# A change to a kernel

A Trainium2 kernel in Tile for eight cores. Each change is traced through the code before it is run; then its result is given, and at the end why.

## The inputs

From the reference program:

~~~python
D_MODEL = 1024
BATCH = 1
SEQ = 512
DEPTH = 1
HEAD_DIM = 64
SSD_HEADS = 16
SSD_GROUPS = 2
SSD_STATE = 128
SSD_CONV = 4
SSD_CHUNK = 128
SSD_WIDTH = SSD_HEADS * HEAD_DIM
SSD_BC_WIDTH = SSD_GROUPS * SSD_STATE
SSD_XBC_WIDTH = SSD_WIDTH + 2 * SSD_BC_WIDTH
FOX_HEADS = 16
FOX_WIDTH = FOX_HEADS * HEAD_DIM
Q_BLOCK = 128
MIX_WIDTH = SSD_WIDTH + FOX_WIDTH
D_FF = 2816
FFN_CONV = 3
NORM_EPS = 1e-6
Z_END = SSD_WIDTH
XBC_END = Z_END + SSD_XBC_WIDTH
DT_END = XBC_END + SSD_HEADS
Q_END = DT_END + FOX_WIDTH
K_END = Q_END + FOX_WIDTH
V_END = K_END + FOX_WIDTH
IN_COLS = V_END + FOX_HEADS
kernel_name = 'hybrid_ssd_fox_convffn_layer'
_drawn_inputs = setup_float32
def setup_float32(seed: int = 0) -> dict:
    key = jax.random.key(0)
    ks = jax.random.split(key, 20)
    L = DEPTH
    def nrm(k, shape, scale):
        return jax.random.normal(k, shape, jnp.float32) * scale
    def gain(k, n):
        return 1.0 + 0.02 * jax.random.normal(k, (L, n), jnp.float32)
    dt = jnp.exp(jax.random.uniform(ks[5], (L, SSD_HEADS), jnp.float32, math.log(1e-3), math.log(1e-1)))
    dt_bias = dt + jnp.log(-jnp.expm1(-dt))
    return {
        'x': nrm(ks[0], (BATCH, SEQ, D_MODEL), 1.0),
        'norm_mix_w': gain(ks[1], D_MODEL),
        'w_in': nrm(ks[2], (L, D_MODEL, IN_COLS), D_MODEL ** -0.5),
        'ssd_conv_w': nrm(ks[3], (L, SSD_CONV, SSD_XBC_WIDTH), SSD_CONV ** -0.5),
        'ssd_conv_b': nrm(ks[4], (L, SSD_XBC_WIDTH), 0.02),
        'ssd_dt_bias': dt_bias,
        'ssd_a_log': jnp.log(jax.random.uniform(ks[6], (L, SSD_HEADS), jnp.float32, 1.0, 16.0)),
        'ssd_d': 1.0 + 0.1 * jax.random.normal(ks[7], (L, SSD_HEADS), jnp.float32),
        'ssd_norm_w': gain(ks[8], SSD_WIDTH),
        'fox_f_bias': jax.random.uniform(ks[9], (L, FOX_HEADS), jnp.float32, 2.0, 5.0),
        'fox_q_norm_w': gain(ks[10], HEAD_DIM),
        'fox_k_norm_w': gain(ks[11], HEAD_DIM),
        'w_out': nrm(ks[12], (L, MIX_WIDTH, D_MODEL), MIX_WIDTH ** -0.5),
        'norm_ffn_w': gain(ks[13], D_MODEL),
        'w_up': nrm(ks[14], (L, D_MODEL, 2 * D_FF), D_MODEL ** -0.5),
        'ffn_conv_w': nrm(ks[15], (L, FFN_CONV, 2 * D_FF), FFN_CONV ** -0.5),
        'ffn_conv_b': nrm(ks[16], (L, 2 * D_FF), 0.02),
        'w_down': nrm(ks[17], (L, D_FF, D_MODEL), D_FF ** -0.5),
    }
def setup_float32(seed=0):
    import zlib
    import numpy as np
    out = dict(_drawn_inputs(seed))
    spreads = {}
    factors = {'norm_mix_w': 2.676,
     'ssd_conv_b': 3.407,
     'ssd_norm_w': 4.867,
     'fox_q_norm_w': 8.0,
     'fox_k_norm_w': 8.0,
     'norm_ffn_w': 4.27,
     'ffn_conv_b': 4.466,
     'ssd_d': 22.612}
    for name, (base, spread) in spreads.items():
        noise = np.random.default_rng([zlib.crc32(name.encode()), seed]).standard_normal(out[name].shape)
        drawn = base * np.exp(spread * noise) if base else spread * noise
        out[name] = jnp.asarray(drawn.astype(out[name].dtype))
    for name, factor in factors.items():
        out[name] = (out[name] * factor).astype(out[name].dtype)
    return out
def setup_inputs():
    return {k: jnp.asarray(v).astype(jnp.bfloat16) for k, v in setup_float32(0).items()}
~~~

## The kernel

This version passes the check below. Parts that the changes do not touch are left out, as marked.

~~~python
import concourse.bass as bass
import concourse.tile as tile
from concourse import mybir
BF = mybir.dt.bfloat16
F32 = mybir.dt.float32
F16 = mybir.dt.float16
ALU = mybir.AluOpType
ACT = mybir.ActivationFunctionType
AX = mybir.AxisListType
EPS = 1e-6
ALL = ("core_a", "core_b", "hbm")
PROJ = {"z": 0, "x": 1024, "q": 2576, "k": 3600, "v": 4624}
# ... lines 13 to 22 left out
def kernel(tc, ins, outs):
    nc = tc.nc
    G = [list(range(8))]
    sy, ve, sc, gp, pe = nc.sync, nc.vector, nc.scalar, nc.gpsimd, nc.tensor
    sb = tc.sbuf_pool(name="sb", bufs=1)
    psp = tc.psum_pool(name="ps", bufs=8)
    wk = tc.sbuf_pool(name="wk", bufs=2)
    wk3 = tc.sbuf_pool(name="wk3", bufs=4)
    with sb as sb, psp as psp, wk as wk, wk3 as wk3:
        def T(shape, dt, name, tag=None):
            return sb.tile(shape, dt, name=name, tag=tag or name)
        def PS(shape=(128, 512), dt=F32):
            return psp.tile(list(shape), dt, name="ps", tag="ps")
# ... lines 36 to 41 left out
        x_in = ins["x"][0]
        xs = T([128, 4, 1024], BF, "xs", "big0")
        for i in range(4):
            sy.dma_start(out=xs[:, i, :], in_=x_in[i * 128:(i + 1) * 128, :])
        nc.scalar.preload_act_table_set("natural_log_exp_and_others")
        pid = sy.partition_id()
        grp = pid // 4
        win = ins["w_in"][0]
        stgA = T([8, 128], BF, "stgA")
        stg = T([14, 128], BF, "stg")
        sc.dma_start(out=stgA[:], in_=ins["norm_mix_w"][0].rearrange("(k p) -> k p", p=128))
        small = T([128, 8], BF, "small")
        sc.dma_start(out=small[:, 0:2], in_=ins["ssd_dt_bias"][0].partition_broadcast(128))
        sc.dma_start(out=small[:, 2:4], in_=ins["fox_f_bias"][0].partition_broadcast(128))
        sc.dma_start(out=small[:, 4:6], in_=ins["ssd_a_log"][0].partition_broadcast(128))
        ident = T([128, 128], BF, "ident")
        gp.memset(ident[:], 1.0)
        gp.affine_select(out=ident[:], in_=ident[:], compare_op=ALU.is_equal, fill=0.0, base=0, pattern=[[-1, 128]], channel_multiplier=1)
        idh = T([128, 128], F16, "idh")
        gp.tensor_copy(out=idh[:], in_=ident[:])
        epsT = T([128, 1], F32, "epsT")
        gp.memset(epsT[:], EPS)
        gp.dma_start(out=small[:, 6:8], in_=ins["ssd_d"][0].partition_broadcast(128))
        for n, nm in ((12, "fox_q_norm_w"), (13, "fox_k_norm_w")):
            gp.dma_start(out=stg[n:n + 1, :].rearrange("a (h c) -> a h c", h=2), in_=ins[nm][0:1, :].unsqueeze(1).broadcast_to([1, 2, 64]))
        gp.dma_start(out=stg[0:8, :], in_=ins["ssd_norm_w"][0].rearrange("(k p) -> k p", p=128))
        gp.dma_start(out=stg[8:12, :], in_=ins["norm_ffn_w"][0].rearrange("(k p) -> k p", p=128))
        def wcols(col, n):
            return win[:, bass.ds(col, n)].rearrange("(k p) c -> p k c", p=128)
        wv = T([128, 8, 132], BF, "wv")
        sy.dma_start(out=wv[:, :, 0:128], in_=wcols(pid * 128 + 4624, 128))
        sy.dma_start(out=wv[:, :, 128:130], in_=wcols(pid * 2 + 2560, 2))
        sy.dma_start(out=wv[:, :, 130:132], in_=wcols(pid * 2 + 5648, 2))
        wt = {}
        def loadw(nm, col, n=128):
            wt[nm] = T([128, 8, n], BF, "w" + nm)
            sy.dma_start(out=wt[nm][:], in_=wcols(col, n))
        stc = T([8, 2, 128], BF, "stc")
        gp.memset(stc[:], 0.0)
# ... lines 81 to 93 stand in the diff
        for u in range(2):
            sy.dma_start(out=stf[4 * u:4 * u + 3, :], in_=ins["ffn_conv_w"][0][:, bass.ds(pid * 352 + u * 2816, 352)])
            sy.dma_start(out=stf[4 * u + 3:4 * u + 4, :], in_=ins["ffn_conv_b"][:, bass.ds(pid * 352 + u * 2816, 352)])
        wo = T([128, 16, 512], BF, "wo")
        for i in range(2):
            sy.dma_start(out=wo[:, i * 8:(i + 1) * 8, :], in_=ins["w_out"][0][i * 1024:(i + 1) * 1024, :].rearrange("(k p) c -> p k c", p=128))
        blk = pid // 2
        half = pid % 2
# ... lines 102 to 114 stand in the diff
                sy.dma_start(out=w[:], in_=ins["w_down"][0].rearrange("(r q) c -> q r c", q=352)[o:o + m])
        idf = T([128, 128], F32, "idf")
        gp.tensor_copy(out=idf[:], in_=ident[:])
        oneT = T([128, 1], F32, "oneT")
        gp.memset(oneT[:], 1.0)
        dAt = T([128, 4, 128], F32, "dAt")
        gp.memset(dAt[:], 0.0)
        ones_sc = T([128, 512], F32, "ones_sc")
        gp.memset(ones_sc[:], 1.0)
        onesr = T([128, 512], BF, "onesr")
        gp.memset(onesr[:], 1.0)
        def lnexp(out, in_, tmp, bias, scale=1.0):
            sc.activation(out=tmp, in_=in_, func=ACT.Ln, bias=bias, scale=scale)
            sc.activation(out=out, in_=tmp, func=ACT.Exp, scale=-0.5)
        mcol = T([128, 128], BF, "mcol")
        gp.memset(mcol[:], 0.0)
        gp.affine_select(out=mcol[:], in_=mcol[:], compare_op=ALU.is_ge, fill=-1e30, base=0, pattern=[[1, 128]], channel_multiplier=-1)
        selc = T([128, 4], F32, "selc")
        gp.tensor_tensor(out=selc[:], in0=idf[:, 0:4], in1=idf[:, 64:68], op=ALU.add)
        gp.tensor_tensor(out=selc[:], in0=selc[:], in1=idf[:, 96:100], op=ALU.add)
        gp.tensor_scalar(out=selc[:, 2:4], in0=selc[:, 2:4], scalar1=-1.0, scalar2=0.0, op0=ALU.mult, op1=ALU.add)
        sel = T([128, 4, 128], BF, "sel")
        gp.tensor_copy(out=sel[:], in_=selc[:].unsqueeze(2).broadcast_to([128, 4, 128]))
        blk64 = T([128, 128], BF, "blk64")
        gp.memset(blk64[:], 0.0)
        gp.memset(blk64[0:64, 0:64], 1.0 / 64)
        gp.memset(blk64[64:128, 64:128], 1.0 / 64)
        mrow = T([128, 128], BF, "mrow")
        gp.memset(mrow[:], 0.0)
        gp.affine_select(out=mrow[:], in_=mrow[:], compare_op=ALU.is_ge, fill=-1e30, base=0, pattern=[[-1, 128]], channel_multiplier=1)
        onesb = T([128, 128], BF, "onesb")
        gp.memset(onesb[:], 1.0)
        ones512 = T([128, 128], BF, "ones512")
        gp.memset(ones512[:], 1.0 / 512)
        MS = tc.manual_schedule(engines={mybir.EngineType.PE, mybir.EngineType.Activation, mybir.EngineType.DVE, mybir.EngineType.SP})
        with MS:
            hT = T([128, 8, 512], F16, "hT")
            ss = T([128, 4], F32, "ss")
            xn = T([128, 4, 1024], F16, "xn", "big1")
            rstd = T([128, 4], F32, "rstd")
            lns = T([128, 4], F32, "lns")
            tps = [PS((128, 2, 512), F16) for _ in range(4)]
            coef = T([128, 4], F32, "coef")
            ve.memset(coef[:, 2:4], -1.0)
            smf = T([128, 8], F32, "smf")
            pA = T([128, 8], F32, "pA")
            def sumsq(i):
                sq = wk.tile([128, 1024], BF, name="sqx", tag="sqx")
                if i % 2 == 0:
                    sc.activation(out=sq[:], in_=xs[:, i, :], func=ACT.Square, accum_out=ss[:, i:i + 1])
                else:
                    ve.scalar_tensor_tensor(out=sq[:], in0=xs[:, i, :], scalar=1.0, in1=xs[:, i, :], op0=ALU.mult, op1=ALU.mult, accum_out=ss[:, i:i + 1])
            def rs(i):
                lnexp(rstd[:, i:i + 1], ss[:, i:i + 1], lns[:, i:i + 1], epsT[:], 1.0 / 1024)
            def norm_t(i):
                ve.tensor_scalar(out=xn[:, i, :], in0=xs[:, i, :], scalar1=rstd[:, i:i + 1], scalar2=None, op0=ALU.mult)
                for k in range(8):
                    pe.transpose(tps[k // 2][:, k % 2, i * 128:(i + 1) * 128], xn[:, i, k * 128:(k + 1) * 128], idh[:])
            def evac(k, lo, hi, on_dve):
                if on_dve:
                    ve.tensor_scalar(out=hT[:, k, lo:hi], in0=tps[k // 2][:, k % 2, lo:hi], scalar1=pA[:, k:k + 1], scalar2=None, op0=ALU.mult)
                else:
                    sc.activation(out=hT[:, k, lo:hi], in_=tps[k // 2][:, k % 2, lo:hi], func=ACT.Copy, scale=pA[:, k:k + 1])
            keep_warm(10)
            sumsq(1)
            sumsq(0)
            rs(0)
            norm_t(0)
            keep_warm(1)
            rs(1)
            sumsq(3)
            sumsq(2)
            norm_t(1)
            keep_warm(2, 256)
            pst = PS((128, 8), BF)
            pe.transpose(pst[:], stgA[:], ident[0:8, 0:8])
            ve.tensor_copy(out=pA[:], in_=pst[:])
            rs(2)
            rs(3)
            norm_t(2)
            norm_t(3)
            keep_warm(1)
            ve.tensor_copy(out=smf[:], in_=small[:])
# ... lines 198 to 203 stand in the diff
            for k in range(8):
                for i in range(4):
# ... lines 206 to 323 stand in the diff
            ve.scalar_tensor_tensor(out=au[:], in0=u4f, scalar=-1.0, in1=u4f, op0=ALU.mult, op1=ALU.max)
            eu = T([128, 16], F32, "eu")
            sc.activation(out=eu[:], in_=au[:], func=ACT.Exp, scale=-1.0)
            sc.activation(out=eu[:], in_=eu[:], func=ACT.Ln, bias=oneT[:])
            ve.tensor_scalar(out=coef[:, 0:2], in0=coef[:, 0:2], scalar1=-1.0, scalar2=None, op0=ALU.mult)
            sp = T([128, 4, 4], F32, "sp")
# ... lines 330 to 524 stand in the diff
            gsq = wk.tile([128, 8, 128], BF, name="gsq", tag="sqx")
            ve.tensor_tensor(out=gsq[:], in0=ssdR[:], in1=ssdR[:], op=ALU.mult)
            gpz = PS((128, 2, 128))
            for g in range(2):
                for r in range(4):
                    pe.matmul(gpz[:, g, :], lhsT=ones512[:], rhs=gsq[:, 4 * g + r, :], start=(r == 0), stop=(r == 3))
            gl = T([128, 2, 128], F32, "gl")
            gr = T([128, 2, 128], BF, "gr")
            lnexp(gr[:], gpz[:], gl[:], epsT[:])
            ssdN = T([128, 8, 128], BF, "ssdN")
            for g in range(2):
                ve.tensor_tensor(out=ssdN[:, 4 * g:4 * g + 4, :], in0=ssdR[:, 4 * g:4 * g + 4, :], in1=gr[:, g, :].unsqueeze(1).broadcast_to([128, 4, 128]), op=ALU.mult)
            keep_warm(3)
            x1f = T([128, 4, 128], F32, "x1f")
            pay = T([128, 4, 128], BF, "pay")
            xsq = T([128, 4, 128], BF, "xsq")
            xga = T([128, 2, 8, 2, 128], BF, "xga", "big1")
            xg = [xga[:, n] for n in range(2)]
            po = [PS((128, 2, 128)) for _ in range(2)]
            ssl = T([128, 128], F32, "ssl")
            def ag(n):
                with tc.collective(replica_groups=G, shared_outs=[xg[n]], sems=1, stream=f"c{n}") as cc:
                    inc = cc.remote_dma_broadcast_einops(xg[n].rearrange("p r t f -> p r (t f)"), pay[:, 2 * n:2 * n + 2, :].rearrange("p t f -> p (t f)"), remote_sem=cc.sems[0], repeat="R p f -> S p R f")
                    cc.wait_inc(cc.sems[0], inc, acquire=[xg[n]])
            for n in range(2):
                for t in (2 * n, 2 * n + 1):
                    cs = slice(t * 128, (t + 1) * 128)
                    pe.matmul(po[n][:, t % 2, :], lhsT=xown[:, cs], rhs=ident[:], start=(t % 2 == 0), stop=False)
# ... lines 553 to 556 left out
                for t in (2 * n, 2 * n + 1):
                    cs = slice(t * 128, (t + 1) * 128)
                    for k in range(8):
                        pe.matmul(po[n][:, t % 2, :], lhsT=wo[:, 8 + k, cs], rhs=foxR[:, k, :], start=False, stop=(k == 7 and t % 2 == 1))
                ve.tensor_tensor(out=pay[:, 2 * n:2 * n + 2, :], in0=po[n][:], in1=pS[:, 8 + 2 * n:10 + 2 * n].unsqueeze(2).broadcast_to([128, 2, 128]), op=ALU.mult)
                sc.activation(out=xsq[:, 2 * n:2 * n + 2, :], in_=po[n][:], func=ACT.Square)
# ... lines 563 to 565 left out
            p = PS((128, 128))
            for t in range(4):
                pe.matmul(p[:], lhsT=onesb[:], rhs=xsq[:, t, :], start=(t == 0), stop=(t == 3))
            sc.copy(out=ssl[:], in_=p[:])
            ssR = T([128, 8, 128], F32, "ssR")
            with tc.collective(replica_groups=G, shared_outs=[ssR[:]], sems=1, stream="d") as cc:
                inc = cc.remote_dma_broadcast_einops(ssR[:], ssl[:], remote_sem=cc.sems[0], repeat="R p f -> S p R f")
                cc.wait_inc(cc.sems[0], inc, acquire=[ssR[:]])
# ... lines 574 to 577 left out
            p = PS()
            for t in range(4):
                pe.transpose(p[:, t * 128:(t + 1) * 128], x1f[:, t, :], idf[:])
# ... lines 581 to 584 left out
            ve.tensor_tensor(out=rF[:], in0=ssv[:, :, 0, :], in1=ssv[:, :, 1, :], op=ALU.add)
            lnF = wk.tile([128, 512], F32, name="lnF", tag="f2k")
            rFf = rF[:].rearrange("p a b -> p (a b)")
            lnexp(rFf, rFf, lnF[:], epsT[:], 1.0 / 1024)
            nc.scalar.preload_act_table_set("silu_and_others")
# ... lines 590 to 592 left out
            def up_mm(i, u, n):
                o, m = HS[i]
                if n == 0:
                    up[i, u] = PS()
                for q in range(4):
                    h, t = q // 2, q % 2
                    pe.matmul(up[i, u][0:m, :], lhsT=wup[u][:, h * 4 + n * 2 + t, o:o + m], rhs=xgv[n][:, :, h, t, :], start=(n == 0 and q == 0), stop=(n == 1 and q == 3))
            hps = {}
            def up_ev(i, u):
                o, m = HS[i]
                hp = wk3.tile([128, 514], BF, name="hp", tag="hp")
                gp.memset(hp[:, 0:2], 0.0)
                ve.tensor_tensor(out=hp[0:m, 2:514], in0=up[i, u][0:m, :], in1=rFf[0:m, :], op=ALU.mult)
# ... lines 606 to 608 left out
            def up_conv(i, u):
                o, m = HS[i]
                if u == 0 or i == 2:
                    p2 = PS()
# ... lines 613 to 618 left out
                else:
# ... lines 620 to 633 left out
                    with tc.collective(replica_groups=G, shared_outs=[aR[:]], sems=1, stream=f"e{i}") as cc:
                        inc = cc.remote_dma_broadcast_einops(aR[:], aS[:].rearrange("p a b c -> p (a b) c"), remote_sem=cc.sems[0], rearrange="R P S F -> S P R F")
                        cc.wait_inc(cc.sems[0], inc, acquire=[aR[:]])
# ... lines 637 to 668 left out
            for c in range(2):
                down(2, c)
                ve.tensor_tensor(out=yb[c][:], in0=D[c][:], in1=x1r[:, c * 256:(c + 1) * 256], op=ALU.add)
                with tc.collective(replica_groups=G, shared_outs=[yR[:, c]], sems=1, stream=f"f{c}") as cc:
                    inc = cc.remote_dma_broadcast_einops(yR[:, c], yb[c][:], remote_sem=cc.sems[0], repeat="R p f -> S p R f")
                    cc.wait_inc(cc.sems[0], inc, acquire=[yR[:, c]])
# ... lines 675 to 680 left out
~~~

## The check

Each version is built for the chip and then run in the instruction-level simulator with its race detector on. The run must end, and the outputs must be finite and agree with the reference within bounds. A version can fail by a data race, a semaphore race, a deadlock, NaN or inf, wrong values, a read of memory that it has not written, or a refusal by the build. The simulator fills memory that was never written with NaN and refuses most reads of bytes that still belong to an earlier tile. Tile gives a tile its slot at its first write; tiles of one tag take their slots in the order in which the code first writes them, while other ready work may be reordered; a deadlock over slots is found when the kernel is built. The race detector takes semaphore waits and drains, with what follows from them, as order. Queue order serves between TensorE's matmuls and transposes, except in the row-tile case below; on another engine it does not order a compute instruction's write after an earlier compute instruction's read, whatever the distance. It also counts as data races, when nothing orders them, two engines on one PSUM bank and 32-partition quadrant, reads included; two matmuls from different row tiles of one tiling mode into one bank and quadrant; and two Pool instructions in which different Q7 cores both read or both write the same 16 partitions, the cores being counted from each operand's start partition. A wait on an engine's compute instruction covers its earlier compute instructions. Most reads of SBUF or PSUM bytes last written under another tensor's name are refused, padding included.

## Change 1, to the kernel above

~~~diff
--- before.py
+++ after.py
@@ -81,13 +81,13 @@
         cw = ins["ssd_conv_w"][0]
         cb = ins["ssd_conv_b"]
         bcol = grp * 128 + (pid // 2) % 2 * 256 + pid % 2 * 64
-        loadw("q", pid * 128 + 2576)
+        sy.dma_start(out=stc[0:4, 1, 0:64], in_=cw[:, bass.ds(bcol + 1024, 64)])
+        sy.dma_start(out=stc[4:5, 1, 0:64], in_=cb[:, bass.ds(bcol + 1024, 64)])
         sy.dma_start(out=stc[0:4, 0, :], in_=cw[:, bass.ds(pid * 128, 128)])
         sy.dma_start(out=stc[4:5, 0, :], in_=cb[:, bass.ds(pid * 128, 128)])
-        sy.dma_start(out=stc[0:4, 1, 0:64], in_=cw[:, bass.ds(bcol + 1024, 64)])
-        sy.dma_start(out=stc[4:5, 1, 0:64], in_=cb[:, bass.ds(bcol + 1024, 64)])
+        loadw("BC", bcol + 2048, 64)
+        loadw("q", pid * 128 + 2576)
         loadw("k", pid * 128 + 3600)
-        loadw("BC", bcol + 2048, 64)
         loadw("x", pid * 128 + 1024)
         loadw("z", pid * 128)
         stf = T([8, 352], BF, "stf")
@@ -102,13 +102,13 @@
         xown = T([128, 512], BF, "xown")
         sy.dma_start(out=xown[:], in_=x_in[bass.ds(blk * 128, 128), bass.ds(half * 512, 512)])
         wup = []
-        for u in range(2):
-            w = T([128, 8, 352], BF, f"wup{u}")
-            wup.append(w)
-            sy.dma_start(out=w[:], in_=ins["w_up"][0][:, bass.ds(pid * 352 + u * 2816, 352)].rearrange("(k p) c -> p k c", p=128))
         HS = [(0, 128), (128, 128), (256, 96)]
         wd = []
-        def load_wd():
+        def load_ffn():
+            for u in range(2):
+                w = T([128, 8, 352], BF, f"wup{u}")
+                wup.append(w)
+                sy.dma_start(out=w[:], in_=ins["w_up"][0][:, bass.ds(pid * 352 + u * 2816, 352)].rearrange("(k p) c -> p k c", p=128))
             for i, (o, m) in enumerate(HS):
                 w = T([m, 8, 512], BF, f"wd{i}")
                 wd.append(w)
@@ -198,6 +198,11 @@
             for k in range(8):
                 evac(k, 0, 512, k % 2 == 0 or k == 7)
             sc.activation(out=coef[:, 0:2], in_=smf[:, 4:6], func=ACT.Exp)
+            dsk = T([128, 1], F32, "dsk")
+            ve.tensor_scalar(out=dsk[0:64], in0=smf[0:64, 6:7], scalar1=0.5, scalar2=None, op0=ALU.mult)
+            ve.tensor_scalar(out=dsk[64:128], in0=smf[64:128, 7:8], scalar1=0.5, scalar2=None, op0=ALU.mult)
+            diD = T([128, 128], BF, "diD")
+            ve.tensor_scalar(out=diD[:], in0=ident[:], scalar1=dsk[:], scalar2=None, op0=ALU.mult)
             vS = T([128, 4, 128], F16, "vS")
             u4 = T([128, 4, 4], F32, "u4")
             vps = [PS((128, 2, 132)) for _ in range(2)]
@@ -206,118 +211,211 @@
                     pe.matmul(vps[i // 2][:, i % 2, :], lhsT=hT[:, k, i * 128:(i + 1) * 128], rhs=wv[:, k, :], start=(k == 0 and i % 2 == 0), stop=(k == 7 and i % 2 == 1))
             for n in range(2):
                 ve.tensor_tensor(out=u4[:, 2 * n:2 * n + 2, :], in0=vps[n][:, :, 128:132], in1=smf[:, 0:4].unsqueeze(1).broadcast_to([128, 2, 4]), op=ALU.add)
-            def projT(nm, m=128):
-                p = PS()
+            pq = {}
+            def proj(nm):
+                m = 64 if nm == "BC" else 128
+                pq[nm] = PS()
                 for k in range(8):
-                    pe.matmul(p[0:m, :], lhsT=wt[nm][:, k, :], rhs=hT[:, k, :], start=(k == 0), stop=(k == 7))
-                return p
-            pads = {}
-            def padded(nm, p, m, on_act):
-                pad = T([m, 515], F16, "pad" + nm)
-                gp.memset(pad[:, 0:3], 0.0)
-                if on_act:
-                    sc.copy(out=pad[:, 3:515], in_=p[0:m, :])
-                else:
-                    ve.tensor_copy(out=pad[:, 3:515], in_=p[0:m, :])
-                pads[nm] = pad
-            nrm = {}
-            def qk_a(n, nm):
-                pq = projT(nm)
+                    pe.matmul(pq[nm][0:m, :], lhsT=wt[nm][:, k, :], rhs=hT[:, k, :], start=(k == 0), stop=(k == 7))
+            def v_out(n):
+                sc.copy(out=vS[:, 2 * n:2 * n + 2, :], in_=vps[n][:, :, 0:128])
+            prs = {}
+            def par_t():
+                prs["S"] = PS((128, 14), BF)
+                pe.transpose(prs["S"][:], stg[:], ident[0:14, 0:14])
+            def par_c():
+                ve.tensor_copy(out=pS[:], in_=prs["S"][:])
+                ve.tensor_scalar(out=wqk[:, 0:1], in0=pS[:, 12:13], scalar1=0.125, scalar2=None, op0=ALU.mult)
+                ve.tensor_copy(out=wqk[:, 1:2], in_=pS[:, 13:14])
+            pS = T([128, 14], F32, "pS")
+            wqk = T([128, 2], F32, "wqk")
+            pC = T([128, 2, 8], F32, "pC")
+            dgc = T([128, 2, 5, 128], BF, "dgc")
+            pF = T([128, 3, 8], F32, "pF")
+            def cvp_t():
+                prs["C"] = PS((128, 2, 16), BF)
+                for n in range(2):
+                    pe.transpose(prs["C"][:, n, 0:8], stc[:, n, :], ident[0:8, 0:8])
+            def cvp_c():
+                ve.tensor_copy(out=pC[:], in_=prs["C"][:, :, 0:8])
+            def diags(n):
+                for j in range(5):
+                    gp.tensor_scalar(out=dgc[:, n, j, :], in0=ident[:], scalar1=pC[:, n, j:j + 1], scalar2=0.5, op0=ALU.mult, op1=ALU.mult)
+            def ffp_t():
+                prs["F"] = PS((128, 3, 8), BF)
+                for i, (o, m) in enumerate(HS):
+                    pe.transpose(prs["F"][0:m, i, :], stf[:, o:o + m], ident[0:8, 0:8])
+            def ffp_c():
+                for i, (o, m) in enumerate(HS):
+                    ve.tensor_copy(out=pF[0:m, i, :], in_=prs["F"][0:m, i, :])
+            nrm, qkt = {}, {}
+            def qk_a(nm):
                 q2 = wk.tile([128, 512], BF, name="q2", tag="q2")
-                sc.activation(out=q2[:], in_=pq[:], func=ACT.Square)
-                return pq, q2
-            qkt = {}
-            def qk_m(nm, q2):
+                sc.activation(out=q2[:], in_=pq[nm][:], func=ACT.Square)
+                qkt[nm] = q2
+            def qk_m(nm):
                 m = PS()
-                pe.matmul(m[:], lhsT=blk64[:], rhs=q2[:], start=True, stop=True)
+                pe.matmul(m[:], lhsT=blk64[:], rhs=qkt[nm][:], start=True, stop=True)
                 qkt[nm] = m
             def qk_r(nm):
                 ln = wk.tile([128, 512], F32, name="ln", tag="f2k")
                 ri = wk.tile([128, 512], F32, name="ri", tag="ri")
                 lnexp(ri[:], qkt[nm][:], ln[:], epsT[:])
                 qkt[nm] = ri
-            def qk_n(n, nm, pq):
+            def qk_n(nm):
+                n = 0 if nm == "q" else 1
                 nrm[nm] = T([128, 512], F16, "n" + nm)
-                ve.scalar_tensor_tensor(out=nrm[nm][:], in0=pq[:], scalar=wqk[:, n:n + 1], in1=qkt[nm][:], op0=ALU.mult, op1=ALU.mult)
-            sst = {}
-            def ssd_em(j):
+                ve.scalar_tensor_tensor(out=nrm[nm][:], in0=pq[nm][:], scalar=wqk[:, n:n + 1], in1=qkt[nm][:], op0=ALU.mult, op1=ALU.mult)
+            cum = T([128, 512], F32, "cum")
+            R = T([128, 512], BF, "R")
+            r1 = T([128, 512], F32, "r1")
+            negA = T([128, 4, 2], F32, "negA")
+            def cum_t():
+                prs["r"] = PS()
+                for i in range(4):
+                    pe.transpose(prs["r"][:, i * 128:(i + 1) * 128], dAt[:, i, :], idf[:])
+            def cum_s():
+                ve.tensor_tensor_scan(out=cum[:], data0=ones_sc[:], data1=prs["r"][:], initial=0.0, op0=ALU.mult, op1=ALU.add)
+            def r_hi(on_act=False):
+                if on_act:
+                    sc.copy(out=R[:], in_=cum[:])
+                else:
+                    ve.tensor_copy(out=R[:], in_=cum[:])
+            def r_res():
+                ve.tensor_tensor(out=r1[64:128], in0=cum[64:128, :], in1=R[64:128], op=ALU.subtract)
+            def r_mid():
+                ve.tensor_copy(out=R[64:128], in_=r1[64:128])
+            def r_lo():
+                ve.tensor_tensor(out=R[96:128], in0=r1[96:128], in1=R[96:128], op=ALU.subtract)
+            def neg_t():
+                prs["a"] = PS((128, 4, 4))
+                for i in range(4):
+                    pe.transpose(prs["a"][:, i, :], cum[0:4, i * 128:(i + 1) * 128], idf[0:4, 0:4])
+            def neg_c():
+                ve.tensor_scalar(out=negA[:], in0=prs["a"][:, :, 0:2], scalar1=-1.0, scalar2=None, op0=ALU.mult)
+            pads, ths = {}, {}
+            for nm, m in (("BC", 64), ("x", 128)):
+                pads[nm] = T([m, 515], F16, "pad" + nm)
+                gp.memset(pads[nm][:, 0:3], 0.0)
+            bcS = T([64, 512], F16, "bcS")
+            cvx = T([128, 512], F16, "cvx")
+            zs = T([128, 512], BF, "zs")
+            def pad(nm, on_act=False):
+                m = 64 if nm == "BC" else 128
+                if on_act:
+                    sc.copy(out=pads[nm][:, 3:515], in_=pq[nm][0:m, :])
+                else:
+                    ve.tensor_copy(out=pads[nm][:, 3:515], in_=pq[nm][0:m, :])
+            def conv(nm):
+                n, m = (1, 64) if nm == "BC" else (0, 128)
+                p2 = PS()
+                pe.matmul(p2[0:m, :], lhsT=dgc[0:m, n, 4, 0:m], rhs=onesr[0:m, :], start=True, stop=False)
+                for j in range(4):
+                    pe.matmul(p2[0:m, :], lhsT=dgc[0:m, n, j, 0:m], rhs=pads[nm][:, j:j + 512], start=False, stop=(j == 3))
+                pq[nm] = p2
+            def th(nm):
+                m = 64 if nm == "BC" else 128
+                ths[nm] = T([m, 512], F32, "th" + nm)
+                sc.activation(out=ths[nm][:], in_=pq[nm][0:m, :], func=ACT.Tanh, scale=0.5 if nm == "z" else 1.0)
+            def gate(nm):
+                m = 64 if nm == "BC" else 128
+                ve.scalar_tensor_tensor(out={"BC": bcS, "x": cvx, "z": zs}[nm][:], in0=ths[nm][:], scalar=1.0, in1=pq[nm][0:m, :], op0=ALU.add, op1=ALU.mult)
+            bcR = T([64, 8, 512], F16, "bcR", "big0")
+            BCT = T([128, 2, 512], F16, "BCT")
+            def exchange():
+                with tc.collective(replica_groups=G, shared_outs=[bcR[:]], sems=1, stream="bc") as cc:
+                    inc = cc.remote_dma_broadcast_einops(bcR[:], bcS[:], remote_sem=cc.sems[0], repeat="R p f -> S p R f")
+                    cc.wait_inc(cc.sems[0], inc, acquire=[bcR[:]])
+                for b in range(2):
+                    sy.dma_start(out=BCT[b * 64:(b + 1) * 64], in_=bcR[:].rearrange("p (g a b) f -> p g a b f", g=2, a=2)[:, bass.ds(grp, 1), :, b, :].rearrange("p g a f -> p (g a) f"))
+                load_ffn()
+            Es, Eps, cbs, yps = {}, {}, {}, {}
+            xdt = T([128, 4, 2, 64], BF, "xdt")
+            ssdS = T([128, 4, 2, 128], BF, "ssdS")
+            ssdR = T([128, 8, 128], BF, "ssdR")
+            def x_t():
+                prs["x"] = PS((128, 4, 128), F16)
+                for i in range(4):
+                    pe.transpose(prs["x"][:, i, :], cvx[:, i * 128:(i + 1) * 128], idh[:])
+            def x_dt(h):
+                ve.tensor_tensor(out=xdt[:, :, h, :], in0=prs["x"][:].rearrange("p a (h c) -> p a h c", h=2)[:, :, h, :],
+                                 in1=sph[:, :, h:h + 1].broadcast_to([128, 4, 64]), op=ALU.mult)
+            def em(j, h):
                 n = 512 - 128 * j
-                sst[j] = [None]
-                for h in range(2):
-                    ep = PS()
-                    pe.matmul(ep[:, 0:n], lhsT=sel[:, h, :], rhs=R[:, j * 128:512], start=True, stop=False)
-                    pe.matmul(ep[:, 0:128], lhsT=ident[:], rhs=mcol[:], start=False, stop=True)
-                    sst[j].append(ep)
-            def ssd_cb(j):
+                ep = PS()
+                pe.matmul(ep[:, 0:n], lhsT=sel[:, h, :], rhs=R[:, j * 128:512], start=True, stop=False)
+                pe.matmul(ep[:, 0:128], lhsT=ident[:], rhs=mcol[:], start=False, stop=True)
+                Eps[j, h] = ep
+            def ee(j, h):
                 n = 512 - 128 * j
-                cbp = PS()
-                pe.matmul(cbp[:, 0:n], lhsT=BCT[:, 0, j * 128:(j + 1) * 128], rhs=BCT[:, 1, j * 128:512], start=True, stop=True)
-                sst[j][0] = cbp
-            def ssd_e(j):
+                Es[j, h] = T([128, n], BF, f"E{j}{h}")
+                sc.activation(out=Es[j, h][:], in_=Eps[j, h][:, 0:n], func=ACT.Exp, bias=negA[:, j, h:h + 1])
+            def cb_(j):
                 n = 512 - 128 * j
-                for h in range(2):
-                    E = T([128, n], BF, f"E{j}{h}")
-                    sc.activation(out=E[:], in_=sst[j][1 + h][:, 0:n], func=ACT.Exp, bias=negA[:, j, h:h + 1])
-                    sst[j].append(E)
-            def ssd_w(j):
+                cbs[j] = PS()
+                pe.matmul(cbs[j][:, 0:n], lhsT=BCT[:, 0, j * 128:(j + 1) * 128], rhs=BCT[:, 1, j * 128:512], start=True, stop=True)
+            def w_(j, h):
                 n = 512 - 128 * j
-                for h in range(2):
-                    W = wk3.tile([128, 512], BF, name="W", tag="W")
-                    ve.tensor_tensor(out=W[:, 0:n], in0=sst[j][0][:, 0:n], in1=sst[j][3 + h][:], op=ALU.mult)
-                    Ws[j, h] = W
-            def ssd_y(j):
-                n = 512 - 128 * j
-                for h in range(2):
-                    pe.matmul(yp[64 * h:64 * h + 64, j * 128:512], lhsT=xdt[:, j, h, :], rhs=Ws[j, h][:, 0:n], start=False, stop=(j == 3))
+                ve.tensor_tensor(out=Es[j, h][:], in0=cbs[j][:, 0:n], in1=Es[j, h][:], op=ALU.mult)
+            def y0():
+                yps[0] = PS()
+                pe.matmul(yps[0][:], lhsT=diD[:], rhs=cvx[:], start=True, stop=False)
+            def y_(j, h):
+                pe.matmul(yps[0][64 * h:64 * h + 64, j * 128:512], lhsT=xdt[:, j, h, :], rhs=Es[j, h][:], start=False, stop=(j == 3))
+            def ssd_z():
+                ve.tensor_tensor(out=ssdS[:, :, 0, :], in0=yps[0][:].rearrange("p (a b) -> p a b", a=4), in1=zs[:].rearrange("p (a b) -> p a b", a=4), op=ALU.mult)
+            def ssd_send(on_act=False):
+                if on_act:
+                    sc.copy(out=ssdS[:, :, 1, :], in_=ssdS[:, :, 0, :])
+                else:
+                    ve.tensor_copy(out=ssdS[:, :, 1, :], in_=ssdS[:, :, 0, :])
+                with tc.collective(replica_groups=G, shared_outs=[ssdR[:]], sems=1, stream="a") as cc:
+                    inc = cc.remote_dma_broadcast_einops(ssdR[:], ssdS[:].rearrange("p a b c -> p (a b) c"), remote_sem=cc.sems[0], rearrange="R P S F -> S P R F")
+                    cc.wait_inc(cc.sems[0], inc, acquire=[ssdR[:]])
             foxS = T([128, 4, 2, 128], BF, "foxS")
-            Pns, PTs, ops = {}, {}, {}
-            Sps, Sms = {}, {}
-            def fox_s(i, h):
+            foxR = T([128, 8, 128], BF, "foxR")
+            Sm, Pm, nms, ls, PTp, PT, ops = {}, {}, {}, {}, {}, {}, {}
+            def fs(i, h):
                 n = 128 * (i + 1)
                 hs = slice(64 * h, 64 * h + 64)
                 Sp = PS()
                 pe.matmul(Sp[:, 0:n], lhsT=nrm["q"][hs, i * 128:(i + 1) * 128], rhs=nrm["k"][hs, 0:n], start=True, stop=False)
                 pe.matmul(Sp[:, 0:n], lhsT=sel[:, 2 + h, :], rhs=R[:, 0:n], start=False, stop=False)
                 pe.matmul(Sp[:, n - 128:n], lhsT=ident[:], rhs=mrow[:], start=False, stop=True)
-                Sms[i, h] = Sp
-            def fox_p(i, h):
+                Sm[i, h] = Sp
+            def fm(i, h):
                 n = 128 * (i + 1)
-                Sp = Sms[i, h]
-                nm_ = wk3.tile([128, 1], F32, name="nm", tag="nm")
-                ve.tensor_reduce(out=nm_[:], in_=Sp[:, 0:n], axis=AX.X, op=ALU.max, negate=True)
-                Pm = wk3.tile([128, 512], F16, name="Pm", tag="Pm")
-                l_ = wk3.tile([128, 1], F32, name="l", tag="l")
-                sc.activation(out=Pm[:, 0:n], in_=Sp[:, 0:n], func=ACT.Exp, bias=nm_[:], accum_out=l_[:])
-                Sps[i, h] = Pm, l_
-            def fox_n(i, h):
+                nms[i, h] = T([128, 1], F32, f"nm{i}{h}")
+                ve.tensor_reduce(out=nms[i, h][:], in_=Sm[i, h][:, 0:n], axis=AX.X, op=ALU.max, negate=True)
+            def fp(i, h):
                 n = 128 * (i + 1)
-                Pm, l_ = Sps[i, h]
-                ve.reciprocal(out=l_[:], in_=l_[:])
-                Pn = wk3.tile([128, 512], F16, name="Pn", tag="Pn")
-                ve.tensor_scalar(out=Pn[:, 0:n], in0=Pm[:, 0:n], scalar1=l_[:], scalar2=None, op0=ALU.mult)
-                Pns[i, h] = Pn
-            def fox_t(i, h):
-                ptp = PS((128, 4, 128), F16)
+                Pm[i, h] = T([128, n], F16, f"Pm{i}{h}")
+                ls[i, h] = T([128, 1], F32, f"l{i}{h}")
+                sc.activation(out=Pm[i, h][:], in_=Sm[i, h][:, 0:n], func=ACT.Exp, bias=nms[i, h][:], accum_out=ls[i, h][:])
+            def fn(i, h):
+                ve.reciprocal(out=ls[i, h][:], in_=ls[i, h][:])
+                ve.tensor_scalar(out=Pm[i, h][:], in0=Pm[i, h][:], scalar1=ls[i, h][:], scalar2=None, op0=ALU.mult)
+            def ft(i, h):
+                PTp[i, h] = PS((128, 4, 128), F16)
                 for j in range(i + 1):
-                    pe.transpose(ptp[:, j, :], Pns[i, h][:, j * 128:(j + 1) * 128], idh[:])
-                PTs[i, h] = ptp
-            def fox_c(i, h, on_act=False):
-                ptp = PTs[i, h]
-                PT = wk3.tile([128, 4, 128], F16, name="PT", tag="PT")
+                    pe.transpose(PTp[i, h][:, j, :], Pm[i, h][:, j * 128:(j + 1) * 128], idh[:])
+            def fc(i, h, on_act=False):
+                PT[i, h] = T([128, i + 1, 128], F16, f"PT{i}{h}")
                 if on_act:
-                    sc.copy(out=PT[:, 0:i + 1, :], in_=ptp[:, 0:i + 1, :])
+                    sc.copy(out=PT[i, h][:], in_=PTp[i, h][:, 0:i + 1, :])
                 else:
-                    ve.tensor_copy(out=PT[:, 0:i + 1, :], in_=ptp[:, 0:i + 1, :])
-                PTs[i, h] = PT
-            def fox_v(i, h):
-                if h == 0:
+                    ve.tensor_copy(out=PT[i, h][:], in_=PTp[i, h][:, 0:i + 1, :])
+            def fv(i, h):
+                if i not in ops:
                     ops[i] = PS((128, 128))
                 hs = slice(64 * h, 64 * h + 64)
                 for j in range(i + 1):
-                    pe.matmul(ops[i][hs, :], lhsT=vS[:, j, hs], rhs=PTs[i, h][:, j, :], start=(j == 0), stop=(j == i))
-            def fox_o(i):
-                ve.tensor_copy(out=foxS[:, i, 0, :], in_=ops[i][:])
-                sc.copy(out=foxS[:, i, 1, :], in_=ops[i][:])
+                    pe.matmul(ops[i][hs, :], lhsT=vS[:, j, hs], rhs=PT[i, h][:, j, :], start=(j == 0), stop=(j == i))
+            def fo(i, b, on_act=False):
+                if on_act:
+                    sc.copy(out=foxS[:, i, b, :], in_=ops[i][:])
+                else:
+                    ve.tensor_copy(out=foxS[:, i, b, :], in_=ops[i][:])
             ve.tensor_scalar(out=u4[:, :, 2:4], in0=u4[:, :, 2:4], scalar1=-1.0, scalar2=None, op0=ALU.mult)
             au = T([128, 16], F32, "au")
             u4f = u4[:].rearrange("p a b -> p (a b)")
@@ -330,195 +428,168 @@
             ve.scalar_tensor_tensor(out=sp[:].rearrange("p a b -> p (a b)"), in0=u4f, scalar=0.0, in1=eu[:], op0=ALU.max, op1=ALU.add)
             for c in (0, 2, 3):
                 ve.tensor_tensor(out=dAt[:, :, c * 32:c * 32 + 4], in0=sp[:], in1=coef[:].unsqueeze(1).broadcast_to([128, 4, 4]), op=ALU.mult)
-            pq, q2 = qk_a(0, "q")
-            for n in range(2):
-                sc.copy(out=vS[:, 2 * n:2 * n + 2, :], in_=vps[n][:, :, 0:128])
-            pst = PS((128, 14), BF)
-            pe.transpose(pst[:], stg[:], ident[0:14, 0:14])
-            prm = PS((128, 2, 16), BF)
-            for n in range(2):
-                pe.transpose(prm[:, n, 0:8], stc[:, n, :], ident[0:8, 0:8])
-            pC = T([128, 2, 8], F32, "pC")
-            ve.tensor_copy(out=pC[:], in_=prm[:, :, 0:8])
-            pS = T([128, 14], F32, "pS")
-            ve.tensor_copy(out=pS[:], in_=pst[:])
-            dgc = T([128, 2, 5, 128], BF, "dgc")
-            for n in (1, 0):
-                for j in range(5):
-                    gp.tensor_scalar(out=dgc[:, n, j, :], in0=ident[:], scalar1=pC[:, n, j:j + 1], scalar2=0.5, op0=ALU.mult, op1=ALU.mult)
-            wqk = T([128, 2], F32, "wqk")
-            ve.tensor_scalar(out=wqk[:, 0:1], in0=pS[:, 12:13], scalar1=0.125, scalar2=None, op0=ALU.mult)
-            ve.tensor_copy(out=wqk[:, 1:2], in_=pS[:, 13:14])
-            def conv(n, nm, m=128):
-                p2 = PS()
-                pe.matmul(p2[0:m, :], lhsT=dgc[0:m, n, 4, 0:m], rhs=onesr[0:m, :], start=True, stop=False)
-                for j in range(4):
-                    pe.matmul(p2[0:m, :], lhsT=dgc[0:m, n, j, 0:m], rhs=pads[nm][:, j:j + 512], start=False, stop=(j == 3))
-                return p2
-            def silu(out, p2, scale, m=128):
-                th = wk.tile([128, 512], F32, name="th", tag="ri")
-                sc.activation(out=th[0:m, :], in_=p2[0:m, :], func=ACT.Tanh, scale=scale)
-                return lambda: ve.scalar_tensor_tensor(out=out, in0=th[0:m, :], scalar=1.0, in1=p2[0:m, :], op0=ALU.add, op1=ALU.mult)
-            pk, k2 = qk_a(1, "k")
-            qk_m("q", q2)
-            qk_r("q")
-            rp = PS()
-            for i in range(4):
-                pe.transpose(rp[:, i * 128:(i + 1) * 128], dAt[:, i, :], idf[:])
-            cum = T([128, 512], F32, "cum")
-            ve.tensor_tensor_scan(out=cum[:], data0=ones_sc[:], data1=rp[:], initial=0.0, op0=ALU.mult, op1=ALU.add)
-            pbc = projT("BC", 64)
-            qk_m("k", k2)
-            qk_r("k")
-            nc.scalar.preload_act_table_set("exp_and_others")
-            padded("BC", pbc, 64, False)
-            qk_n(0, "q", pq)
-            ap_ = PS((128, 4, 4))
-            for i in range(4):
-                pe.transpose(ap_[:, i, :], cum[0:4, i * 128:(i + 1) * 128], idf[0:4, 0:4])
-            pcv = conv(1, "BC", 64)
-            R = T([128, 512], BF, "R")
-            r1 = T([128, 512], F32, "r1")
-            ve.tensor_copy(out=R[:], in_=cum[:])
-            qk_n(1, "k", pk)
-            ve.tensor_tensor(out=r1[64:128], in0=cum[64:128, :], in1=R[64:128], op=ALU.subtract)
-            bcS = T([64, 512], F16, "bcS")
-            f = silu(bcS[:], pcv, 1.0, 64)
-            f()
-            bcR = T([64, 8, 512], F16, "bcR", "big0")
-            BCT = T([128, 2, 512], F16, "BCT")
-            with tc.collective(replica_groups=G, shared_outs=[bcR[:]], sems=1, stream="bc") as cc:
-                inc = cc.remote_dma_broadcast_einops(bcR[:], bcS[:], remote_sem=cc.sems[0], repeat="R p f -> S p R f")
-                cc.wait_inc(cc.sems[0], inc, acquire=[bcR[:]])
-            for b in range(2):
-                sy.dma_start(out=BCT[b * 64:(b + 1) * 64], in_=bcR[:].rearrange("p (g a b) f -> p g a b f", g=2, a=2)[:, bass.ds(grp, 1), :, b, :].rearrange("p g a f -> p (g a) f"))
-            load_wd()
-            ve.tensor_copy(out=R[64:128], in_=r1[64:128])
-            ve.tensor_tensor(out=R[96:128], in0=r1[96:128], in1=R[96:128], op=ALU.subtract)
-            negA = T([128, 4, 2], F32, "negA")
-            ve.tensor_scalar(out=negA[:], in0=ap_[:, :, 0:2], scalar1=-1.0, scalar2=None, op0=ALU.mult)
-            pxp = projT("x")
-            padded("x", pxp, 128, True)
-            pz = projT("z")
-            U = [(i, h) for i in (3, 2, 1, 0) for h in range(2)]
-            fox_s(*U[0])
-            fox_s(*U[1])
-            fox_p(*U[0])
-            fox_p(*U[1])
-            px = conv(0, "x")
-            ssd_em(0)
-            cvx = T([128, 512], F16, "cvx")
-            silu(cvx[:], px, 1.0)()
-            pfp = PS((128, 3, 8), BF)
-            for i, (o, m) in enumerate(HS):
-                pe.transpose(pfp[0:m, i, :], stf[:, o:o + m], ident[0:8, 0:8])
-            pF = T([128, 3, 8], F32, "pF")
-            for i, (o, m) in enumerate(HS):
-                ve.tensor_copy(out=pF[0:m, i, :], in_=pfp[0:m, i, :])
-            dgF = T([128, 18, 128], BF, "dgF")
+            sph = T([128, 4, 4], F32, "sph")
+            ve.tensor_scalar(out=sph[:], in0=sp[:], scalar1=0.5, scalar2=None, op0=ALU.mult)
+            cvp_t()
+            proj("BC")
+            v_out(1)
+            sc.preload_act_table_set("exp_and_others")
+            cvp_c()
+            diags(1)
+            proj("k")
+            pad("BC")
+            v_out(0)
+            diags(0)
+            conv("BC")
+            qk_a("k")
+            cum_t()
+            th("BC")
+            qk_m("k")
+            proj("q")
+            gate("BC")
+            sc.preload_act_table_set("natural_log_exp_and_others")
+            cum_s()
+            exchange()
             for k in range(8):
                 gp.tensor_scalar(out=wo[:, k, :], in0=wo[:, k, :], scalar1=pS[:, k:k + 1], scalar2=1.0, op0=ALU.mult, op1=ALU.mult)
+            qk_r("k")
+            r_hi()
+            proj("x")
+            r_res()
+            qk_a("q")
+            r_mid()
+            r_lo()
+            qk_m("q")
+            pad("x", True)
+            em(1, 1)
+            par_t()
+            neg_t()
+            qk_r("q")
+            par_c()
+            conv("x")
+            neg_c()
+            qk_n("k")
+            qk_n("q")
+            sc.preload_act_table_set("exp_and_others")
+            em(0, 0)
+            proj("z")
+            th("x")
+            ee(0, 0)
+            gate("x")
+            ee(1, 1)
+            cb_(0)
+            th("z")
+            cb_(2)
+            em(0, 1)
+            w_(0, 0)
+            em(1, 0)
+            ee(0, 1)
+            cb_(1)
+            gate("z")
+            fs(3, 0)
+            ee(1, 0)
+            w_(0, 1)
+            em(2, 1)
+            x_t()
+            ee(2, 1)
+            em(3, 0)
+            w_(1, 0)
+            em(2, 0)
+            cb_(3)
+            ee(3, 0)
+            y0()
+            x_dt(1)
+            ffp_t()
+            ffp_c()
+            dgF = T([128, 18, 128], BF, "dgF")
             for i, (o, m) in enumerate(HS):
                 for u in range(2):
                     for j in range(3):
                         if u == 0 or i == 2:
                             gp.tensor_scalar(out=dgF[0:m, i * 6 + u * 3 + j, :], in0=ident[0:m, :], scalar1=pF[0:m, i, 4 * u + j:4 * u + j + 1], scalar2=1.0, op0=ALU.mult, op1=ALU.mult)
-            sph = T([128, 4, 4], F32, "sph")
-            ve.tensor_copy(out=sph[:], in_=sp[:])
-            ve.tensor_scalar(out=sph[:], in0=sph[:], scalar1=0.5, scalar2=None, op0=ALU.mult)
-            dsk = T([128, 1], F32, "dsk")
-            ve.tensor_scalar(out=dsk[0:64], in0=smf[0:64, 6:7], scalar1=0.5, scalar2=None, op0=ALU.mult)
-            ve.tensor_scalar(out=dsk[64:128], in0=smf[64:128, 7:8], scalar1=0.5, scalar2=None, op0=ALU.mult)
-            diD = T([128, 128], BF, "diD")
-            ve.tensor_scalar(out=diD[:], in0=ident[:], scalar1=dsk[:], scalar2=None, op0=ALU.mult)
-            ssd_e(0)
-            fox_s(*U[2])
-            fox_s(*U[3])
-            fox_n(*U[0])
-            fox_p(*U[2])
-            fox_p(*U[3])
-            zs = T([128, 512], BF, "zs")
-            silu(zs[:], pz, 0.5)()
-            xdt = T([128, 4, 2, 64], BF, "xdt")
-            Ws = {}
-            ssd_em(1)
-            tx = PS((128, 4, 128), F16)
-            for i in range(4):
-                pe.transpose(tx[:, i, :], cvx[:, i * 128:(i + 1) * 128], idh[:])
-            for h in range(2):
-                ve.tensor_tensor(out=xdt[:, :, h, :], in0=tx[:].rearrange("p a (h c) -> p a h c", h=2)[:, :, h, :],
-                                 in1=sph[:, :, h:h + 1].broadcast_to([128, 4, 64]), op=ALU.mult)
-            ssd_e(1)
-            fox_n(*U[1])
-            ssd_cb(0)
-            fox_t(*U[0])
-            ssd_em(2)
-            ssd_cb(1)
-            fox_c(*U[0], True)
-            ssd_e(2)
-            ssd_w(0)
-            fox_t(*U[1])
-            ssd_em(3)
-            ssd_cb(2)
-            ssd_cb(3)
-            fox_c(*U[1], True)
-            ssd_e(3)
-            ssd_w(1)
-            yp = PS()
-            pe.matmul(yp[:], lhsT=diD[:], rhs=cvx[:], start=True, stop=False)
-            ssd_y(0)
-            fox_v(*U[0])
-            fox_n(*U[2])
-            ssd_y(1)
-            ssd_w(2)
-            ssd_w(3)
-            fox_v(*U[1])
-            fox_t(*U[2])
-            fox_c(*U[2], True)
-            ssd_y(2)
-            fox_s(*U[4])
-            fox_s(*U[5])
-            ssd_y(3)
-            fox_n(*U[3])
-            ssdS = T([128, 4, 2, 128], BF, "ssdS")
-            ve.tensor_tensor(out=ssdS[:, :, 0, :], in0=yp[:].rearrange("p (a b) -> p a b", a=4), in1=zs[:].rearrange("p (a b) -> p a b", a=4), op=ALU.mult)
-            ve.tensor_copy(out=ssdS[:, :, 1, :], in_=ssdS[:, :, 0, :])
-            ssdR = T([128, 8, 128], BF, "ssdR")
-            with tc.collective(replica_groups=G, shared_outs=[ssdR[:]], sems=1, stream="a") as cc:
-                inc = cc.remote_dma_broadcast_einops(ssdR[:], ssdS[:].rearrange("p a b c -> p (a b) c"), remote_sem=cc.sems[0], rearrange="R P S F -> S P R F")
-                cc.wait_inc(cc.sems[0], inc, acquire=[ssdR[:]])
-            fox_p(*U[4])
-            fox_p(*U[5])
-            fox_v(*U[2])
-            fox_t(*U[3])
-            fox_c(*U[3], True)
-            fox_s(*U[6])
-            fox_s(*U[7])
-            fox_o(3)
-            fox_p(*U[6])
-            fox_p(*U[7])
+            ee(2, 0)
+            fs(2, 1)
+            w_(3, 0)
+            w_(2, 0)
+            fs(2, 0)
+            x_dt(0)
+            w_(2, 1)
+            y_(0, 0)
+            fm(3, 0)
+            fs(1, 0)
+            y_(0, 1)
+            w_(1, 1)
+            fs(0, 0)
+            fp(3, 0)
+            y_(1, 0)
+            fm(2, 0)
+            y_(1, 1)
+            em(3, 1)
+            fm(1, 0)
+            fs(3, 1)
+            fp(2, 0)
+            fn(3, 0)
+            y_(2, 0)
+            ee(3, 1)
+            fm(0, 0)
+            fs(0, 1)
+            fm(3, 1)
+            y_(2, 1)
+            fp(0, 0)
+            fs(1, 1)
+            fp(1, 0)
+            y_(3, 0)
+            w_(3, 1)
+            ft(3, 0)
+            fm(0, 1)
+            fp(3, 1)
+            y_(3, 1)
+            fn(1, 0)
+            ssd_z()
+            ft(1, 0)
+            fc(3, 0, True)
+            fm(2, 1)
+            ssd_send(True)
+            fv(3, 0)
+            fm(1, 1)
+            fp(2, 1)
+            fn(2, 0)
+            fn(3, 1)
+            fp(1, 1)
+            ft(2, 0)
+            fn(2, 1)
+            ft(3, 1)
+            fc(2, 0, True)
+            fn(1, 1)
+            ft(2, 1)
+            fc(1, 0)
+            fc(3, 1, True)
+            ft(1, 1)
+            fc(2, 1)
+            fv(2, 0)
+            fv(1, 0)
+            fp(0, 1)
+            fn(0, 0)
+            fv(3, 1)
+            fc(1, 1)
+            ft(0, 0)
+            fv(2, 1)
+            fn(0, 1)
+            fc(0, 0, True)
+            fv(1, 1)
+            fo(3, 1)
+            ft(0, 1)
+            fo(2, 0, True)
+            fv(0, 0)
+            fo(1, 0)
+            fc(0, 1, True)
+            fo(3, 0)
+            fo(2, 1, True)
+            fv(0, 1)
+            fo(1, 1, True)
+            fo(0, 0, True)
+            fo(0, 1)
             nc.scalar.preload_act_table_set("natural_log_exp_and_others")
-            fox_n(*U[4])
-            fox_v(*U[3])
-            fox_n(*U[5])
-            fox_t(*U[4])
-            fox_t(*U[5])
-            fox_o(2)
-            fox_n(*U[6])
-            fox_n(*U[7])
-            fox_c(*U[4], True)
-            fox_c(*U[5])
-            fox_t(*U[6])
-            fox_t(*U[7])
-            fox_v(*U[4])
-            fox_v(*U[5])
-            fox_c(*U[6], True)
-            fox_c(*U[7])
-            fox_v(*U[6])
-            fox_v(*U[7])
-            fox_o(1)
-            fox_o(0)
-            foxR = T([128, 8, 128], BF, "foxR")
             with tc.collective(replica_groups=G, shared_outs=[foxR[:]], sems=1, stream="b") as cc:
                 inc = cc.remote_dma_broadcast_einops(foxR[:], foxS[:].rearrange("p a b c -> p (a b) c"), remote_sem=cc.sems[0], rearrange="R P S F -> S P R F")
                 cc.wait_inc(cc.sems[0], inc, acquire=[foxR[:]])
~~~

### Trace

1. Hunks in order.
 - Loads: `stc[.., 1, ..]`, `BC`, `q` are reordered on SP.
 - `wup` loads move into `load_ffn()`, now issued from `exchange()`.
 - `dsk` and `diD` move up, reading `smf` and `ident`.
 - The helper block is rewritten: `proj`, `par_t`/`par_c`, `cvp_t`/`cvp_c`, `diags`, `qk_*`, `cum_*`, `r_*`, `neg_*`, `pad`/`conv`/`th`/`gate`, `em`/`ee`/`cb_`/`w_`/`y_`, `fs` to `fo`. PSUM tag `ps` (8 slots) is reused, and wk3 tags `W`, `Pm`, `Pn`, `PT`, `nm`, `l` become named tiles.
 - The main sequence is reordered as a flat list, including the Pool scaling of `wo` by `pS`, the `pC`, `pF`, `R`, `negA` chains and collectives `bc`, `a`, `b`.

2. Loads. `stc` is zeroed by `gp.memset(stc[:], 0.0)` before the four row DMAs, and `cvp_t` transposes all 8 rows afterwards. `loadw("BC", bcol + 2048, 64)` keeps width 64. `wt["k"]`, `wt["x"]`, `wt["z"]` are still loaded before their `proj`. Closed.

3. `load_ffn`. `wup` is a list filled when `exchange()` runs; its printed reader `up_mm` comes far later, so `wup[u]` exists in time. `HS` precedes the function. Closed by that order.

4. `dsk` and `diD`. The preceding lines have `ve.tensor_copy(out=smf[:], in_=small[:])`, so columns 6 and 7 are present. `dsk` is written on partitions 0–63 and 64–127, which together cover what `diD` reads as `scalar1=dsk[:]`. Closed.

5. PSUM slots: does a ninth live `ps` tile appear in code order?
 - Start: vps 2; `cvp_t` 3; `proj("BC")` 4; `v_out(1)` and `cvp_c` bring 2; `proj("k")` 3; `pad("BC")` and `v_out(0)` leave 1.
 - Middle: conv BC 2, `cum_t` 3, `qk_m("k")` 4, `proj("q")` 5, then gate and scan leave 3. By `neg_t` the live set is k, q, m, E11, S, a: 6.
 - Peak: before `ffp_t` live are cb2, cb1, S30, x, E20, cb3, y: 7; `ffp_t` makes 8. `ffp_c` and `ee(2, 0)` leave 6; `fs(2, 1)` and `fs(2, 0)` make 8; `x_dt(0)` and `w_(2, 1)` free two.
 - Late: `em(3, 1)` 7 and `fs(3, 1)` 8, then `fp(2, 0)` and `ee(3, 1)` free two.
 The count never exceeds 8, so no slot cycle appears.

6. `R` and `negA`. `r_hi` copies `cum`; `r_res` reads `R[64:128]`; `r_mid` overwrites it; `r_lo` subtracts on 96–127. All precede `em(1, 1)`, the first reader. `neg_t` reads `cum[0:4]` after `cum_s`; `neg_c` precedes `ee(0, 0)`. Closed by code order.

7. SSD. `w_` multiplies in place into `Es`. `y_(0, 0)` follows `w_(0, 0)`, `y_(1, 1)` follows `w_(1, 1)`, `y_(2, 1)` follows `w_(2, 1)`, and `y_(3, 0)` and `y_(3, 1)` follow `w_(3, 0)` and `w_(3, 1)`. `xdt` halves come from `x_dt(1)` and `x_dt(0)`, both before `y_(0, 0)`. `y0` opens the bank with `start=True` over 512 columns. The two `h` groups then add on partitions 0–63 and 64–127, which are different quadrants. Sound.

8. Attention. For U=(3,0): `fs`, `fm`, `fp`, `fn`, `ft`, `fc`, `fv` stand in that order. For (0,1): `fs(0, 1)`, `fm`, `fp(0, 1)`, `fn(0, 1)`, `ft`, `fc`, `fv(0, 1)`, then the `fo(0, ..)` copies. Both `fv` of block 3 precede `fo(3, 1)`, and likewise for blocks 2 and 1. All eight `(i, b)` pairs of `fo` occur. Each `ops[i]` half is its own quadrant pair, so `start=(j == 0)` in one half clears nothing in the other, as the Trainium skill's PSUM page says zero regions go by quadrants written. Closed.

9. Parameters: who writes each column before its reader?
 - `pC`: `cvp_t()`, `cvp_c()`, then `diags(1)` and `diags(0)`. Written first.
 - `pF`: `ffp_t()`, `ffp_c()`, then the `dgF` loop. Only rows 0–95 of `pF[.., 2, ..]` are written, and `[0:m]` reads the same. Written first.
 - `wqk`: `par_c()` precedes `qk_n("k")` and `qk_n("q")`. Written first.
 - `pS`: `pS = T([128, 14], F32, "pS")` writes nothing. Its only printed writer is `ve.tensor_copy(out=pS[:], in_=prs["S"][:])` in `par_c`.

10. Where is `pS` first read? Directly after `exchange()`:
 `gp.tensor_scalar(out=wo[:, k, :], in0=wo[:, k, :], scalar1=pS[:, k:k + 1], ...)` for k = 0..7. The lines after it are `qk_r("k")`, `r_hi()`, `proj("x")`, and on to `par_t()`, `neg_t()`, `qk_r("q")`, `par_c()`. So trip k=0 reads `pS[:, 0:1]`, k=4 `pS[:, 4:5]` and k=7 `pS[:, 7:8]` before any instruction in the code has written `pS`.

11. Can reordering rescue it? Pool is not in the `manual_schedule` engine set, so the multiply may start late, but dependencies are recorded from traced order. At these eight reads no earlier writer of `pS` exists, so no read-after-write edge is made. The later `par_c` copy is a write after these reads and is ordered behind them. The old code ran `ve.tensor_copy(out=pS[:], in_=pst[:])` well before the same loop; that ordering left with the removed block.

12. Consequence. `pS` has no bytes of its own when read: a tile gets its slot at its first write. Unwritten memory holds NaN, and most reads of bytes of an earlier tile are refused. Either way the access is a read of memory not written. If it were carried through, `wo[:, 0:8, :]` would become NaN and reach `po` through the `ssdN` matmuls.

13. Other places. SBUF shrinks: the wk3 tags W, Pm, Pn and PT held 4 × 1024 bytes each, 16384 in all, against 5120 for all `Pm` tiles plus 5120 for `PT` and 6144 for `th`. `ACT.Tanh` runs after the `exp_and_others` preload and `Ln` after `natural_log_exp_and_others`, so each function's set is active.

14. Weighing. The one fault is the eight Pool reads of `pS` ahead of `par_c`; it holds on every schedule, since no edge can put the write first. A builder complaint about an unallocated tile would be the same fault under another report. The forecast is a read of unwritten memory.

Verdict before the run: it reads memory that it has not written, or goes out of bounds (chance of passing: 3 in 100).

### Result

The version read memory that it had not written, or went out of bounds.

~~~text
concourse.bass_interp.WorkerFailure: Worker process crashed during simulation: 1 (exit code 1), 2 (exit code 1), 3 (exit code 1), 4 (exit code 1), 5 (exit code 1), 6 (exit code 1), 7 (exit code 1), 8 (exit code 1)
Worker 1 raised RuntimeError: Attempt to read data for sbuf tensor pS_340 (id: 52) accessed memory that's uninitialized
(The other workers' errors are in this exception's `raised`, and on stderr.)
~~~

## Trying a fix

Steps 9 to 12 found it. `pS_340` is the `pS` tile, and worker 1's message is the Pool read `scalar1=pS[:, k:k + 1]` placed after `exchange()`. The repair must trace that loop after `par_c()`; moving it leaves the PSUM order as it is.

~~~diff
--- before.py
+++ after.py
@@ -451,6 +451,4 @@
             cum_s()
             exchange()
-            for k in range(8):
-                gp.tensor_scalar(out=wo[:, k, :], in0=wo[:, k, :], scalar1=pS[:, k:k + 1], scalar2=1.0, op0=ALU.mult, op1=ALU.mult)
             qk_r("k")
             r_hi()
@@ -467,4 +465,6 @@
             qk_r("q")
             par_c()
+            for k in range(8):
+                gp.tensor_scalar(out=wo[:, k, :], in0=wo[:, k, :], scalar1=pS[:, k:k + 1], scalar2=1.0, op0=ALU.mult, op1=ALU.mult)
             conv("x")
             neg_c()
~~~

The copy in `par_c` now precedes all eight reads, so each gets its read-after-write wait, and the scaling still precedes the output matmuls. No tile is added and the order of `ps` first writes is unchanged, with a peak of eight. The moved loop feeds neither `diags` nor `conv`. The remaining risk is a fault that the first one hid, in the long reordering or in a left-out line that uses a removed name; that seems modest. Chance of passing: 85 in 100.

The patched version passed the check.

The pass confirms that the code runs clean once the loop stands after `par_c()`, and that no second fault reached the check; the patched version was not run on a chip. The patch cures the fault: the eight multiplies now have the `pS` copy as an earlier writer. It adds no wait beyond that dependence and gives up only the loop's place before `qk_r("k")`. Calling `par_t()` and `par_c()` ahead of the loop would give the same order of write and read, but it would move the first write of a `ps` tile (not run).

## Why change 1 failed

The rule that decides is that most reads of never-written memory are refused, this one included. It comes from the check's statement and the message; the order comes from the code. Before the change, `ve.tensor_copy(out=pS[:], in_=pst[:])` stood ahead of the loop and protected it.

A chip would be harmed, by the code (not run): nothing orders the write before the reads, so `wo[:, 0:8, :]` would be scaled by whatever those bytes hold.

The trace in hindsight. Steps 9 to 11 decided it, for the right cause. One step draws a false conclusion from its numbers, and one misnames what becomes of two tags.

Step 1: the tags `W` and `Pn` do not become named tiles. `w_` now writes its product into `Es[j, h]`, and `fn` writes its product into `Pm[i, h]`.

Step 13: "SBUF shrinks" is false. The figures it sets against the 16384 bytes of the old tags, 5120 for `Pm`, 5120 for `PT` and 6144 for `th`, also add up to 16384, and `nm` and `l` go from four slots each to eight tiles each. The result did not turn on it.

Step 12 left open how the checker reports it; the message settles "uninitialized". The builder complaint that step 14 allowed for did not occur. The trace named no second fault, and the patched version showed none.

To carry over. When a flat reordering moves a parameter's producer into a helper called later, find for each consumer, those on engines outside the manual schedule included, the call that first writes its operand and check that it stands earlier in the code.
